# A change to a kernel

A Trainium2 kernel in Tile. Each change is traced through the code before it is run; then its result is given, and at the end why.

## The inputs

From the reference program:

~~~python
D_MODEL = 1024
BATCH = 1
SEQ = 512
DEPTH = 2
RW_HEADS = 8
RW_HEAD_DIM = 64
RW_WIDTH = RW_HEADS * RW_HEAD_DIM
RW_DECAY_RANK = 64
RW_ICLR_RANK = 64
RW_GATE_RANK = 128
RW_COLS = 3 * RW_WIDTH + RW_DECAY_RANK + RW_ICLR_RANK + RW_GATE_RANK
RW_GN_EPS = 64e-5
RET_HEADS = 4
RET_QK_DIM = 64
RET_V_DIM = 128
RET_QK_WIDTH = RET_HEADS * RET_QK_DIM
RET_V_WIDTH = RET_HEADS * RET_V_DIM
RET_COLS = 2 * RET_QK_WIDTH + 2 * RET_V_WIDTH
RET_CHUNK = 128
ROPE_BASE = 10000.0
SG_GROUPS = 4
SG_CHUNK = 128
SG_WIDTH = 512
SG_GROUP_DIM = SG_WIDTH // SG_GROUPS
SG_COLS = 2 * SG_WIDTH
N_BRANCH = 3
BRANCH_WIDTH = 512
GATE_COLS = N_BRANCH * D_MODEL
IN_COLS = RW_COLS + RET_COLS + SG_COLS + GATE_COLS
D_FF = 2816
CONV_WIDTH = 3
EPS = 1e-6
kernel_name = "hybrid_rwkv7_retention_sgu_gated_merge"
~~~

The reference program's inputs, by name, type and shape:

~~~text
x: float32 [1, 512, 1024]
norm1_g: float32 [2, 1024]
w_in: float32 [2, 1024, 7424]
rw_mu: float32 [2, 1792]
rw_w0: float32 [2, 512]
rw_w_up: float32 [2, 64, 512]
rw_a0: float32 [2, 512]
rw_a_up: float32 [2, 64, 512]
rw_g_up: float32 [2, 128, 512]
rw_k_k: float32 [2, 512]
rw_k_a: float32 [2, 512]
rw_r_k: float32 [2, 8, 64]
rw_lnx_g: float32 [2, 8, 64]
rw_lnx_b: float32 [2, 8, 64]
sg_ln_g: float32 [2, 512]
sg_ln_b: float32 [2, 512]
sg_w_s: float32 [2, 4, 128, 128]
sg_b: float32 [2, 4, 128]
w_branch: float32 [2, 3, 512, 1024]
w_out: float32 [2, 1024, 1024]
norm2_g: float32 [2, 1024]
ffn_w_up: float32 [2, 1024, 5632]
ffn_conv_w: float32 [2, 3, 5632]
ffn_conv_b: float32 [2, 5632]
ffn_w_down: float32 [2, 2816, 1024]
final_g: float32 [1024]
~~~

## The kernel

This version passes the check below. Parts that the changes do not touch are left out, as marked.

~~~python
import math
from contextlib import ExitStack, nullcontext, suppress
import numpy as np
import concourse.bass as bass
from concourse import mybir
F32 = mybir.dt.float32
F32R = mybir.dt.float32r
AF = mybir.ActivationFunctionType
ALU = mybir.AluOpType
AX = mybir.AxisListType
ADD, SUB, MUL, POW, MAX = ALU.add, ALU.subtract, ALU.mult, ALU.pow, ALU.max
L = 2
D = 1024
S = 512
NC = 4
NFF = 22
DFF = 2816
RWC, RETC, SGC = 1792, 1536, 1024
NU, NR, NFP = 31, 16, 39
# ... lines 20 to 28 stand in the diff
EXP_HALF = math.exp(-0.5)
PC = {}
_o = 0
for _n, _w in (("n1", 8), ("mu", 14), ("kk", 4), ("ka", 4), ("a0", 4), ("w0", 4), ("rk", 4), ("lg", 4), ("lb", 4),
               ("n2", 8), ("cw0", 44), ("cw1", 44), ("cw2", 44), ("cb", 44), ("sg", 4), ("sb", 4)):
    PC[_n] = _o
    _o += _w
# ... lines 36 to 42 left out
class Emit:
    def __init__(self, ctx, tc, a, plan=None):
        self.plan, self.used = plan, []
        self.raws, self.parts, self.nraw, self.npart = [], [], 0, 0
        self.pool, self.fp, self.pin, self.keep, self.turn = None, None, False, False, 4
# ... lines 48 to 53 left out
        self.sp = tp("sp", 2)
        self.pa = tp("pa", 4, space=bass.MemoryType.PSUM)
        self.ps = tp("ps", 4, space=bass.MemoryType.PSUM)
        self.dp = tp("dp", 1, space=bass.MemoryType.DRAM)
        self.cnt = 0
    def nm(self, s):
        self.cnt += 1
        return f"{s}_{self.cnt}"
    def u(self, shape=(128, 512), dt=F32, n="u"):
        return self.up.tile(list(shape), dt, name=self.nm(n), tag="u")
    def acc(self, shape=(128, 512)):
        return self.pa.tile(list(shape), F32, name=self.nm("acc"), tag="acc")
    def sm(self, shape=(128, 512)):
        return self.ps.tile(list(shape), F32, name=self.nm("sm"), tag="sm")
    def small(self, shape, n="s", bufs=None):
        kw = {} if bufs is None else {"bufs": bufs}
        return self.sp.tile(list(shape), F32, name=self.nm(n), tag=n, **kw)
    def rw(self, shape, n, bufs):
        return self.rwp.tile(list(shape), F32, name=self.nm(n), tag=n, bufs=bufs)
    def r(self, shape=(128, 512), dt=F32, n="r"):
        return self.rg.tile(list(shape), dt, name=self.nm(n), tag="r")
    def unit(self, name, l, i, c0, n=512):
        at = len(self.used)
        self.used.append((name, l, i, c0, n, self.pool))
        if self.plan is None:
            self.load(self.used[at])
            self.part(self.used[at])
            return self.parts.pop()
        assert self.plan[at] == self.used[at]
        done = 0
        while self.npart < len(self.plan):
            u = self.plan[self.npart]
            if u[5] == "p" and done > 1 and self.npart > at:
                break
            done += 1
            if self.npart > at and (self.npart - at > AHEAD[u[5]] or u[5] == "f" and self.fp is None):
                break
            while self.nraw < len(self.plan) and self.nraw < self.npart + (DEEP if self.plan[self.nraw][5] in ("q", "u") else NRAW):
                self.load(self.plan[self.nraw])
            self.part(u)
        return self.parts.pop(0)
    def kept(self, i):
        if self.keep:
# ... lines 97 to 110 stand in the diff
        else:
            hi, lo = [{"f": self.f, "r": self.r, "u": self.u, "p": self.u, "q": self.u}[pool](dt=F32R, n=t) for t in ("sh", "sl")]
        with self.tc.high_priority() if pool in (None, "p", "q") else nullcontext():
            self.kept(self.nc.scalar.copy(hi[:, :n], raw[:, :n]))
            self.kept(self.nc.vector.tensor_tensor(lo[:, :n], raw[:, :n], hi[:, :n], op=SUB))
        self.parts.append((hi, lo))
        self.npart += 1
    def split(self, src, al=None):
        al = al or self.u
        hi, lo = al(dt=F32R, n="hi"), al(dt=F32R, n="lo")
        self.nc.scalar.copy(hi, src)
        self.nc.vector.tensor_tensor(lo, src, hi, op=SUB)
        return hi, lo
    def mm3(self, ps, w, x, start, stop, **kw):
        (wh, wl), (xh, xl) = w, x
        def mm(*x, **y):
            i = self.nc.tensor.matmul(*x, **y, **kw)
            if self.pin:
                self.tc.keep_in_program_order(i)
        mm(ps, wh, xl, start=start, stop=False)
        mm(ps, wh, xh, start=False, stop=False)
        mm(ps, wl, xh, start=False, stop=stop)
    def matF(self, ps, w, xs):
        for _ in self.matFg(ps, w, xs):
            pass
    def matFg(self, ps, w, xs):
        K = len(xs)
        for k0 in range(0, K, 4):
            nk = min(4, K - k0)
            hi, lo = self.unit(*w[:3], w[3] + k0 * 128, nk * 128)
            for j in range(nk):
                k = k0 + j
                sl = slice(j * 128, j * 128 + 128)
# ... lines 144 to 146 left out
        ps = self.acc()
        self.matF(ps, ("wall", l, idx, 0), self.h)
        return ps
    def supK(self, l, idx):
        pss = [self.acc() for _ in range(NC)]
        for k in range(8):
            w = self.unit("wall", l, idx + k // 2, k % 2 * 512)
            xh, xl = self.h[k]
            for c in range(NC):
                cs = slice(c * 128, c * 128 + 128)
# ... lines 157 to 160 left out
    def supT(self, l, idx):
        w = []
        for cs in ((0, 1), (2, 3)):
            pss = [self.acc() for _ in cs]
            for k in range(8):
                if len(w) == k:
                    w.append(self.unit("wall", l, idx + k // 2, k % 2 * 512))
                xh, xl = self.h[k]
                for ps, c in zip(pss, cs):
                    self.mm3(ps, (xh[:, c * 128:c * 128 + 128], xl[:, c * 128:c * 128 + 128]), w[k], k == 0, k == 7)
                if cs[0] and k in (2, 5):
                    yield None, None
            for c in cs:
                yield c, pss[c % 2]
    def norm_z(self, st, xj, gname):
        g = self.p(gname, len(st["z"]))
        hi, lo = self.u(dt=F32R, n="hi"), self.u(dt=F32R, n="lo")
        if self.keep and not st["z"]:
            self.kept(self.nc.vector.tensor_scalar(hi, xj, g, None, op0=MUL))
        else:
            self.kept(self.nc.scalar.activation(hi, xj, AF.Copy, scale=g))
        self.kept(self.nc.vector.scalar_tensor_tensor(lo, xj, g, hi, op0=MUL, op1=SUB))
        st["z"].append((hi, lo))
    def norm_sq(self, st, xj):
        sq = self.u(n="sq")
        self.kept(self.nc.scalar.activation(sq, xj, AF.Square))
        if st["acc"] is not None:
            self.kept(self.nc.vector.tensor_tensor(sq, st["acc"], sq, op=ADD))
        st["acc"] = sq
    def turned(self, o, T, t, q):
        self.nc.vector.transpose(T.rearrange("p (f j d) -> p j f d", j=4, d=32), t.rearrange("p (j f d) -> p j f d", j=4, d=32))
        d = self.trip(T, q)
        for f in range(4):
            q.dma_start(o[32 * f:32 * f + 32, :].rearrange("d (a x) -> d a x", a=4), d[:, f * 128:f * 128 + 128].rearrange("(a d) x -> d a x", d=32))
    def trip(self, t, q):
        d = self.dp.tile([128, 512], F32, name=self.nm("tr"))
        q.dma_start(d, t)
        return d
# ... lines 199 to 218 stand in the diff
        nc = self.nc
        pt = self.sm((128, 4))
        for c in range(NC):
            self.tc.keep_in_program_order(nc.tensor.matmul(pt[:, c:c + 1], st["acc"][:, c * 128:c * 128 + 128], self.c("ones")[:, 0:1], start=True, stop=True))
        ms = self.small((128, 4), "ms")
        nc.vector.tensor_scalar(ms, pt, 1.0 / D, 1e-6, op0=MUL, op1=ADD)
        self.rsT = self.small((128, 4), "rs")
        nc.gpsimd.tensor_tensor(self.rsT, ms, self.c("mhalf")[:, 0:4], op=POW)
    def norm_rows(self):
        pb = self.sm()
        for c in range(NC):
            self.tc.keep_in_program_order(self.nc.tensor.transpose(pb[:, c * 128:c * 128 + 128], self.rsT[:, c:c + 1].to_broadcast([128, 128]), self.c("ident")))
        self.rsF = self.small((128, 512), "rsF", bufs=1)
        self.nc.scalar.copy(self.rsF, pb)
    def norm_bcast(self, st, cols):
        nc, po = self.nc, self.tc.keep_in_program_order
        hi, lo = st["sq"]
        pb = self.sm()
        po(nc.tensor.matmul(pb, self.ones, lo, start=True, stop=False))
        po(nc.tensor.matmul(pb, self.ones, hi, start=False, stop=True))
        rms = self.u(n="rms")
        nc.scalar.activation(rms, pb, AF.Sqrt, scale=1.0 / D, bias=self.c("eps"))
        self.rsF = self.small((128, 512), "rsF", bufs=1)
        for c in range(NC):
            cs = slice(c * 128, c * 128 + 128)
            nc.vector.reciprocal(self.rsF[:, cs], rms[:, cs])
# ... lines 245 to 250 left out
    def firstK(self, st):
        self.h, self.pin = st["z"], True
        pss = [self.acc() for _ in FIRST]
        for k in range(8):
            if k == 6:
                self.norm_stats(st)
            elif k == 7:
                self.norm_rows()
            hi, lo = self.unit("wk0", 0, k, 0)
            cs = [slice(i * 128, i * 128 + 128) for i in range(NC)]
            if k == 0:
                for w, x in ((hi, 0), (hi, 1), (lo, 0)):
                    for ps, s in zip(pss, cs):
                        self.tc.keep_in_program_order(self.nc.tensor.matmul(ps, w[:, s], self.h[0][x], start=w is hi and x == 0, stop=False))
                continue
            for ps, s in zip(pss, cs):
                self.mm3(ps, (hi[:, s], lo[:, s]), self.h[k], False, k == 7)
        self.pin = False
        return pss
    def firstF(self, l, ids, st, at):
        self.h = st["z"]
        pss = [self.acc() for _ in ids]
        gs = [self.matFg(ps, ("wall", l, i, 0), self.h) for ps, i in zip(pss, ids)]
        self.pin = True
        for i, g in enumerate(gs + gs):
            if i == at:
                self.norm_bcast(st, l and ids[0] == 12)
            next(g)
        self.pin = False
        return pss
    def c(self, n):
        i = list(CC).index(n)
        end = list(CC.values())[i + 1] if i + 1 < len(CC) else NCC
        return self.con[:, CC[n]:end]
    def p(self, n, j):
        return self.pc[:, PC[n] + j:PC[n] + j + 1]
# ... lines 287 to 293 stand in the diff
        V.memset(self.rst, 1.0)
        wu = self.acc()
        for i in range(5):
            nc.tensor.matmul(wu[:, 0:256], self.rst[:, 0:128], self.rst[:, 256:512], start=True, stop=True)
        st = self.norm_new()
        first = tc.tile_pool(name="x0", bufs=1)
        x0 = first.__enter__().tile([128, 520], F32, name="x0g", tag="x0g")
        self.pc = x0[:, 512:520]
        xs = [x0[:, 0:512]] + [self.u(n="x") for _ in range(7)]
        self.keep = True
        with tc.high_priority():
            for j in range(8):
                q, o, i = (nc.scalar, xs[j], a["xT"][:, j, :]) if j in (1, 3) else (nc.sync, xs[j], a["xT"][:, j, :])
                tc.keep_in_program_order(q.dma_start(*((o, i) if j else (x0, a["x0g"]))))
                if self.plan and j in (0, 1, 2):
                    self.load(self.plan[self.nraw], nc.sync if j else nc.scalar)
        tc.keep_in_program_order(nc.scalar.copy(self.small((128, 1), "ms"), self.rst[:, 0:1]))
        tc.keep_in_program_order(nc.scalar.copy(self.ones, self.rst[:, 0:128]))
        for step in "z0 w z1 w z2 w z3 s0 s1 w z4 s2 z5 s3 w c z6 s4 w z7 s5 s6 s7 w w".split():
            if step == "w":
                if self.plan:
                    if self.nraw == self.npart:
                        self.load(self.plan[self.nraw])
                    self.part(self.plan[self.npart])
            elif step == "c":
                g1 = self.pc
                self.load_pc(0)
                tc.keep_in_program_order(nc.scalar.dma_start(self.con, a["con"]))
                self.pc, g1 = g1, self.pc
            elif step[0] == "z":
                self.norm_z(st, xs[int(step[1])], "n1")
            else:
                self.norm_sq(st, xs[int(step[1])])
        self.keep, self.pc = False, g1
        first.__exit__(None, None, None)
        xd = [a["xT"][:, j, :] for j in range(8)]
        for l in range(L):
            mg = self.mixer(l, st)
            st = self.norm_new()
            x = self.wout(l, mg, xd, st)
            st["sq"] = self.split(st["acc"])
            act = self.ffn_up(l, st, x if l == L - 1 else None)
            if l == L - 1:
# ... lines 337 to 343 stand in the diff
    def load_pc(self, l):
        self.pc = self.sp.tile([128, NPC], F32, name=self.nm("pc"), tag="pc")
        self.tc.keep_in_program_order(self.nc.scalar.dma_start(self.pc, self.a["pcols"][l]))
    def mixer(self, l, nst):
        self.pool = None
        with self.tc.tile_pool(name=f"rw{l}", bufs=1) as rp:
# ... lines 350 to 352 left out
        for _ in self.filler:
# ... lines 354 to 357 left out
        with self.tc.high_priority():
# ... lines 359 to 366 left out
            self.qk.append(self.f(n="qkT"))
            self.turned(self.qk[c], self.f(n="qkt"), self.ro[c], self.nc.gpsimd)
        self.wsp = self.split(self.ws.rearrange("p g i -> p (g i)"), self.f)
        for step in (sg, sg, out, sg, out, sg, None, out, sg, out, sg):
            next(step) if step else self.sgu_bias()
        yrw, ysg, mg, out, m2 = self.yrw, [], [], [], 0
# ... lines 373 to 380 stand in the diff
            elif step == "H":
                self.ret_heads()
            elif step == "U":
                next(rest), next(rest)
            elif step == "Y":
                yret = self.ret_out()
            elif step == "0":
                mg.append(self.merge(l, 0, len(mg), yrw))
            elif step == "2":
                mg[m2] = self.merge(l, 2, m2, ysg, mg[m2])
                m2 += 1
            else:
                out.append(self.split(self.merge(l, 1, len(out), yret, mg[len(out)], self.nc.vector), self.f))
# ... lines 394 to 399 left out
    def gates(self, l):
        self.gd = {}
        for br in range(3):
            for m in range(8):
                pg = self.acc()
                g = self.matFg(pg, ("wall", l, 34 + br * 8 + m, 0), self.h)
                next(g)
                yield
                next(g)
                t = self.u(n="gth")
                self.nc.vector.tensor_tensor(t, pg, self.rsF, op=MUL)
                self.nc.scalar.activation(t, t, AF.Tanh, scale=0.5)
                d = self.dp.tile([128, 512], F32, name=self.nm("gd"))
# ... lines 413 to 415 left out
    def fill(self, n, pin=False):
        self.pin = pin
        for _ in range(n):
            next(self.filler, None)
        self.pin = False
    def f(self, shape=(128, 512), dt=F32, n="a"):
        return self.fp.tile(list(shape), dt, name=self.nm(n), tag="a")
    def rwkv(self, l, nst):
        nc, V, A, a = self.nc, self.nc.vector, self.nc.scalar, self.a
        T, P = nc.tensor, nc.gpsimd
# ... lines 426 to 428 left out
        po = self.tc.keep_in_program_order if l == 0 else lambda i: i
# ... lines 430 to 459 left out
        for i in range(2):
# ... lines 461 to 467 left out
            hi, lo = self.u(dt=F32R, n="hi"), self.u(dt=F32R, n="lo")
# ... lines 469 to 473 left out
        xb, U, St = [self.rwp.tile([128, 4, 64], F32, name=self.nm(n)) for n in ("XB", "U", "S")]
        hv, po = [slice(0, 64), slice(64, 128)], self.tc.keep_in_program_order
        X, Y, BK, Vf, bv = [], [], [], [], []
# ... lines 477 to 481 left out
        def prep(m):
            k, r, v = kc[m], rc[m], Vf[m]
            ms = slice(m * 128, m * 128 + 128)
# ... lines 485 to 563 left out
        A.activation(gd, gd, AF.Tanh, scale=0.5)
        V.tensor_scalar(gd, gd, 0.5, 0.5, op0=MUL, op1=ADD)
# ... lines 566 to 587 left out
        for b in range(4):
            q, R, O = b % 2, slice(32 * b, 32 * b + 32), slice(32 * (b ^ 1), 32 * (b ^ 1) + 32)
            A.copy(sw[R], pr[O, :, q::2])
            V.tensor_tensor(n2[R], pr[R, :, q::2], sw[R], op=ADD)
# ... lines 592 to 600 left out
        def mm(o, l, r, start=False):
            po(T.matmul(o, l, r, start=start, stop=True, skip_group_check=True))
        while back:
            po(A.copy(*back.pop(0)))
        self.fill(1, True)
        self.fill(FILL[2], True)
        Q = self.sm((128, 2, 4, 64))
        for m, h in mh:
            mm(Q[hv[h], 1, m, :], Y[m][hv[1 - h], 0, 0:64], vop(hv[1 - h], m, 0), m == 0)
        for c in range(8):
# ... lines 611 to 614 left out
            for i in range(2):
                if back and c > 1:
                    po(A.copy(*back.pop(0)))
                if c < 2:
                    bturn(2 * c + i, 1)
            P1 = self.sm((128, 2, 4, 64))
            for m, h in mh if c else ():
# ... lines 622 to 627 stand in the diff
                for h in range(2):
                    m, o = i % 4, 1 - h
                    if c < 7 and i < 4:
                        mm(Q[hv[h], 0, m, :], BK[m][hv[o], c, 1, :], vop(hv[o], m, c), m == 0)
                    elif c < 7:
                        mm(Q[hv[h], 1, m, :], Y[m][hv[o], c + 1, 0:64], vop(hv[o], m, c + 1))
                    if i < 4:
                        mm(P1[hv[h], 1, m, :], GB[hv[h], 8 * m + c, 0:64], xb[hv[h], m, :], c == m == 0)
                    else:
                        mm(P1[hv[o], 0, m, :], Y[m][hv[o], c, 64:128], vop(hv[o], m, c))
            A.copy(U, P1[:, 1])
            self.fill(FILL[2], True)
            for m, h in mh:
                mm(P1[hv[1 - h], 0, m, :], GB[hv[h], 8 * m + c, 64:128], U[hv[h], m, :])
                if c < 7:
                    mm(Q[hv[h], 0, m, :], BK[m][hv[h], c, 0, :], U[hv[h], m, :])
            if c < 7:
                f = F[:, :, c:c + 1].to_broadcast([128, 4, 64])
                if c == 0:
                    V.tensor_tensor(St, Q[:, 0], f, op=MUL)
# ... lines 648 to 653 stand in the diff
                A.copy(y[yr].rearrange("p (m h d) -> p m h d", h=2, d=64)[:, :, h, :], py[hv[1 - h]])
            if c % 2 == 0:
                continue
            h8 = lambda t: t.rearrange("p (h d) -> p h d", d=64)
            s1 = self.small((128, 8), "s1")
            V.tensor_reduce(s1, h8(y), axis=AX.X, op=ADD)
            V.tensor_scalar(s1, s1, 1.0 / 64, None, op0=MUL)
            V.tensor_tensor(h8(y), h8(y), s1.unsqueeze(2).to_broadcast([128, 8, 64]), op=SUB)
            sq = self.r(n="ysq")
            A.activation(sq, y, AF.Square)
            s2 = self.small((128, 8), "s2")
            V.tensor_reduce(s2, h8(sq), axis=AX.X, op=ADD)
            V.tensor_scalar(s2, s2, 1.0 / 64, 64e-5, op0=MUL, op1=ADD)
# ... lines 667 to 673 left out
    def rwkv_out(self, l, yT, bv, gd):
        nc, V, A, T, a = self.nc, self.nc.vector, self.nc.scalar, self.nc.tensor, self.a
        gw, gx = self.split(self.gup, self.f), self.split(gd, self.f)
        self.yrw = []
        for m in range(4):
            ms = slice(m * 128, m * 128 + 128)
            t = self.f(n="yF")
            for c in range(NC):
                q = lambda x: x.rearrange("p (a d) -> p a d", d=32)
                A.activation(q(t[:, 128 * c:128 * c + 128]), yT[c].rearrange("p (a j d) -> p a j d", j=4, d=32)[:, :, m, :], AF.Identity, scale=self.p("lg", m), bias=self.p("lb", m))
            V.tensor_tensor(t, t, bv[m], op=ADD)
            pg = self.sm()
            self.mm3(pg, (gw[0][:, ms], gw[1][:, ms]), gx, True, True)
# ... lines 687 to 689 left out
    def solve(self, G, n2, then):
        V, A, T = self.nc.vector, self.nc.scalar, self.nc.tensor
        flat = lambda t: t.rearrange("p t s -> p (t s)")
        po = self.tc.keep_in_program_order
# ... lines 694 to 714 left out
        V.tensor_tensor(NS, NS, nu.unsqueeze(1).to_broadcast([128, 32, 32]), op=MUL)
# ... lines 716 to 721 left out
        V.tensor_tensor(TS, TS, nu.unsqueeze(2).to_broadcast([128, 32, 32]), op=MUL)
# ... lines 723 to 726 left out
        lo = [slice(64 * h, 64 * h + 32) for h in range(2)]
        hi = [slice(64 * h + 32, 64 * h + 64) for h in range(2)]
# ... lines 729 to 752 left out
    def ret_proj(self, l):
        nc, V, A, a = self.nc, self.nc.vector, self.nc.scalar, self.a
# ... lines 755 to 766 left out
        for c, ps in enumerate(pss):
# ... lines 768 to 771 left out
        for i, out in ((18, self.vt), (22, self.yg)):
# ... lines 773 to 781 left out
            for c, ps in enumerate(pss):
                t = self.u(n="vt")
                A.activation(t, ps, AF.Identity, scale=self.rsT[:, c:c + 1])
                if i == 22:
                    th = self.u(n="sth")
# ... lines 787 to 795 left out
    def rotate(self, l, qs, tabs):
        nc, V, a, po = self.nc, self.nc.vector, self.a, self.tc.keep_in_program_order
        for c in range(NC):
            s = qs.pop(0)
            tab = tabs[c // 2]
            src = s.rearrange("p (h e d) -> p h e d", e=2, d=32)
# ... lines 802 to 814 left out
        A, V = self.nc.scalar, self.nc.vector
# ... lines 816 to 829 left out
    def ret_pair(self, read=(), score=(), state=()):
        nc, V, A, T, po = self.nc, self.nc.vector, self.nc.scalar, self.nc.tensor, self.tc.keep_in_program_order
        hv, hd = [slice(0, 64), slice(64, 128)], [(j, h) for j in range(2) for h in range(2)]
        X, Z = [[self.sm((128, 2, 2, 128)) for _ in range(2)] if cs else None for cs in (read, score)]
# ... lines 834 to 873 left out
        for k, c in enumerate(read):
            y, g = ys[k].rearrange("p j h e -> p (j h) e"), self.yg[c]
            sq = self.u((128, 4, 128), n="rsq")
# ... lines 877 to 894 left out
        nc, V, A, a = self.nc, self.nc.vector, self.nc.scalar, self.a
        self.vg = []
        for c, ps in self.supT(l, 30):
# ... lines 898 to 925 left out
    def sgu_bias(self):
        nc, V = self.nc, self.nc.vector
        bs = self.bs
        pb = self.sm((128, 4, 128))
        for i in (1, 0):
            nc.tensor.matmul(pb, self.ones, self.wsp[i], start=i == 1, stop=i == 0)
        for g in range(4):
            V.scalar_tensor_tensor(bs[:, g, :], pb[:, g, :], self.p("sb", g), bs[:, g, :], op0=MUL, op1=ADD)
    def sgu_out(self, g):
        V, T = self.nc.vector, self.nc.tensor
        pm = self.sm((128, 4, 128))
        for c in range(NC):
            self.tc.keep_in_program_order(T.matmul(pm[:, c, :], self.vg[c][:, g * 128:g * 128 + 128], self.ws[:, g, :], start=True, stop=True))
        t = self.u((128, 4, 128), n="sgm")
        V.scalar_tensor_tensor(t, pm, self.p("sg", g), self.bs[:, g, :].unsqueeze(1).to_broadcast([128, 4, 128]), op0=MUL, op1=ADD)
        t2 = t.rearrange("p c i -> p (c i)")
        V.tensor_tensor(t2, t2, self.ug[g], op=MUL)
        return self.split(t2, self.f)
    def merge(self, l, br, m, y, sum=None, add=None):
# ... lines 945 to 947 left out
        ps = self.acc()
        self.matF(ps, ("wall", l, 58 + br * 4 + m // 2, m % 2 * 512), y)
        nc.vector.scalar_tensor_tensor(t, t, 1.0, ps, op0=ADD, op1=MUL)
        if sum is None:
            return t
        (add or nc.gpsimd).tensor_tensor(sum, sum, t, op=ADD)
        return sum
    def wout(self, l, mg, xd, st):
# ... lines 956 to 962 stand in the diff
            V.scalar_tensor_tensor(xi, ps, 0.5, xi, op0=MUL, op1=ADD)
            out.append(xi)
            self.norm_z(st, xi, "n2")
            self.norm_sq(st, xi)
        return out
    def ffn_up(self, l, st, x):
        nc, V, A = self.nc, self.nc.vector, self.nc.scalar
        nt = [0]
        self.xt = []
        def at(**kw):
            nt[0] += 1
            return (self.f if nt[0] <= NFP else self.r)(dt=F32R, n="ah")
        act, pair = [], []
        first = self.firstF(l, (78, 79, 80), st, 3)
        if l == 0:
            self.fpre = [[self.f(n="pre") for _ in range(4)] for _ in range(4)]
        for i in range(NFF):
            if l == 0 and i % 2 == 0 and 2 <= i <= 10:
                self.presum(l, "f", i)
            if x and i % 2 == 1 and i < 17:
                o = self.r(n="xt")
# ... lines 984 to 994 stand in the diff
                t = self.u(n="cv")
                A.activation(t, u, AF.Identity, scale=self.p("cw2", j), bias=self.p("cb", j))
                V.scalar_tensor_tensor(t[:, 1:], u[:, :511], self.p("cw1", j), t[:, 1:], op0=MUL, op1=ADD)
                V.scalar_tensor_tensor(t[:, 2:], u[:, :510], self.p("cw0", j), t[:, 2:], op0=MUL, op1=ADD)
                cs.append(t)
            g, v = cs
# ... lines 1001 to 1045 stand in the diff
        fg = [self.u(n="fg") for _ in range(2)]
        ss, bias = self.small((128, NC), "fss", 1), self.small((128, NC), "fbi", 1)
# ... lines 1048 to 1055 stand in the diff
        def fetch(src, n):
            o = self.u(n="sp")
            po(nc.sync.dma_start(o[:, :n], src[:, :n]))
            return o, n
        def both(o, n):
            hi, lo = self.f(dt=F32R, n="hi"), self.f(dt=F32R, n="lo")
            po(A.copy(hi[:, :n], o[:, :n]))
            po(V.tensor_tensor(lo[:, :n], o[:, :n], hi[:, :n], op=SUB))
            return hi, lo
        def side(i):
            if i % 4 == 1 and i // 4 < Q:
                raws.append(fetch(act[i // 4][2], 512))
            if i % 8 == 3 and i // 8 < 5:
                raws.append(fetch(act[i // 4 + 1][3], 512))
            if i == 42:
                raws.append(fetch(act[Q - 1][3], 256))
            if i >= 8 and i % 4 == 0:
                ab.append(both(*raws.pop(0)))
            if i >= 10 and i % 8 == 2 and len(s4) < 5:
                s4.append(both(*raws.pop(0)))
        def half(ps):
            t = self.u(n="e")
            po(A.activation(t, ps, AF.Copy, scale=0.5))
            return t
        def addx(ps, h, c):
            y = self.r(n="v")
            for j in range(4):
                v = lambda t: t[:, 128 * j:128 * j + 128].rearrange("p (a d) -> p a d", d=32)
                x = self.xt[4 * h + j][:, c]
                V.scalar_tensor_tensor(v(y), v(ps), 0.5, x, op0=MUL, op1=ADD)
            return y
        def plus(y, ps, z):
            return V.scalar_tensor_tensor(y, ps, 0.5, z, op0=MUL, op1=ADD)
        def square(y, s):
            return A.activation(self.u(n="sq")[:, 0:y.shape[1]], y, AF.Square, accum_out=s)
# ... lines 1091 to 1096 left out
        self.pool, ab, s4, e1, f0, raws, n = "q", [], [], [], [], [], 0
        for q in range(Q):
            self.keep = q > 1
            s, t = act[q][:2]
            for p in (7, 5, 6, 4) if q < Q - 1 else (6, 7, 5, 4):
# ... lines 1102 to 1104 left out
                x, at = {7: (t, 0), 5: (s, 0), 6: (s, 256), 4: (t, 256)}[p]
# ... lines 1106 to 1148 left out
        def post(i):
            r, at = i % 2, i // 2
            if at < 1:
                plus(f0[r], out[1][r], f0[r])
            elif i < 6:
                y = v[1 + r, at - 1]
                V.tensor_tensor(y, y, f0[at - 1], op=ADD)
                square(y, s1[at - 1] if r else ss[:, 1 + at:2 + at])
            elif i == 7:
                for c in range(2):
                    V.tensor_scalar(bias[:, 2 + c:3 + c], ss[:, 2 + c:3 + c], 1.0 / D, 1e-6, op0=MUL, op1=ADD)
            elif i == 8:
                for c in range(2):
                    rs.append(self.small((128, 1), "frs", 4))
                    A.activation(rs[c], s1[c], AF.Sqrt, scale=1.0 / D, bias=bias[:, 2 + c:3 + c])
            elif i == 10:
                for c in range(2):
                    V.reciprocal(rs[c], rs[c])
            elif 10 < i < 15:
                c, h = (i - 11) // 2, (i - 11) % 2
                y = v[1 + h, c]
                V.scalar_tensor_tensor(y, y, rs[c], fg[h], op0=MUL, op1=MUL)
                nc.gpsimd.dma_start(self.a["out"][2 + c, :, 512 * h:512 * h + 512], y)
# ... lines 1172 to 1218 left out
def _constants():
# ... lines 1220 to 1237 left out
    cs = np.stack([np.cos(ang.astype(np.float64)), np.sin(ang.astype(np.float64))], 0)
# ... lines 1239 to 1243 left out
def _chunks(w):
    K, N = w.shape
    return w.reshape(K // 128, 128, N // 128, 128).transpose(2, 1, 0, 3).reshape(N // 128, 128, K)
def _tblock(w):
    return w.reshape(4, 2, 128, 512).transpose(0, 2, 1, 3).reshape(4, 128, 1024)
def _cols(v):
    return v.reshape(-1, 128).T
def _layout(i):
    wall, pcols = [], []
    for l in range(L):
# ... lines 1254 to 1256 left out
        parts = [_chunks(w[:, :RWC])]
        for j in range(3):
            parts.append(_tblock(w[:, RWC + 512 * j:RWC + 512 * j + 512]))
        parts.append(_chunks(w[:, b:b + 512]))
        parts.append(_tblock(w[:, b + 512:b + 1024]))
        parts.append(_chunks(w[:, gate0:]))
        for j in range(3):
            parts.append(_chunks(i["w_branch"][l, j]).reshape(4, 2, 128, 512).transpose(0, 2, 1, 3).reshape(4, 128, 1024))
        parts.append(_chunks(i["w_out"][l]))
        parts.append(_chunks(i["ffn_w_up"][l]).reshape(2, NFF, 128, 1024).transpose(1, 0, 2, 3).reshape(2 * NFF, 128, 1024))
        wall.append(np.concatenate(parts, 0))
        c = {"n1": i["norm1_g"][l], "mu": i["rw_mu"][l], "kk": i["rw_k_k"][l], "ka": i["rw_k_a"][l], "a0": i["rw_a0"][l], "w0": i["rw_w0"][l],
             "rk": i["rw_r_k"][l], "lg": i["rw_lnx_g"][l], "lb": i["rw_lnx_b"][l], "n2": i["norm2_g"][l],
             "cw0": i["ffn_conv_w"][l, 0], "cw1": i["ffn_conv_w"][l, 1], "cw2": i["ffn_conv_w"][l, 2],
             "cb": i["ffn_conv_b"][l], "sg": i["sg_ln_g"][l], "sb": i["sg_ln_b"][l]}
        pcols.append(np.concatenate([_cols(c[n]) for n in PC], 1))
    con, rot = _constants()
    return {
        "xT": i["x"][0].T.reshape(8, 128, S).transpose(1, 0, 2),
# ... lines 1276 to 1283 stand in the diff
    }
class _Noted(Exception):
    pass
def kernel(**inputs):
    import concourse.bacc as _bacc
    import concourse.tile as _tile
    from concourse.bass_utils import run_bass_kernel_spmd as _run
    arrays = {n: np.ascontiguousarray(v) for n, v in _layout({n: np.asarray(v) for n, v in inputs.items()}).items()}
    plan = None
    for last in (False, True):
        nc = _bacc.Bacc("TRN2", target_bir_lowering=False, num_devices=1)
        args = {n: nc.dram_tensor(n, v.shape, F32, kind="ExternalInput").ap() for n, v in arrays.items()}
        args["out"] = nc.dram_tensor("out", (NC, 128, D), F32, kind="ExternalOutput").ap()
# ... lines 1297 to 1304 left out
    return np.ascontiguousarray(y.reshape(1, S, D))
~~~

## The check

Each version is built for the chip and then run in the instruction-level simulator with its race detector on. The run must end, and the outputs must be finite and agree with the reference within bounds. A version can fail by a data race, a semaphore race, a deadlock, NaN or inf, wrong values, a read of memory that it has not written, or a refusal by the build. The simulator fills memory that was never written with NaN and refuses most reads of bytes that still belong to an earlier tile. Tile gives a tile its slot at its first write; tiles of one tag take their slots in the order in which the code first writes them, while other ready work may be reordered; a deadlock over slots is found when the kernel is built. The race detector takes semaphore waits and drains, with what follows from them, as order. Queue order serves between TensorE's matmuls and transposes, except in the row-tile case below; on another engine it does not order a compute instruction's write after an earlier compute instruction's read, whatever the distance. It also counts as data races, when nothing orders them, two engines on one PSUM bank and 32-partition quadrant, reads included; two matmuls from different row tiles of one tiling mode into one bank and quadrant; and two Pool instructions in which different Q7 cores both read or both write the same 16 partitions, the cores being counted from each operand's start partition. A wait on an engine's compute instruction covers its earlier compute instructions. Most reads of SBUF or PSUM bytes last written under another tensor's name are refused, padding included.

## Change 1, to the kernel above

~~~diff
--- before.py
+++ after.py
@@ -20,9 +20,12 @@
 FIRST = (12, 4, 0, 8)
 FILL = (36, 2, 1)
 KEPT = 6
-PRE = {(0, "f", 2): 0, (0, "f", 4): 1, (0, "f", 6): 2, (0, "f", 8): 3, (0, "d", 0): 4, (0, "d", 1): 5, (0, "d", 2): 6, (0, "d", 3): 7,
-       (0, "d", 4): 8, (0, "d", 5): 9, (0, "d", 6): 10}
-SEQ = "0 H G G 0 S 0 U U G G 0 S 0 0 S 2 2 Y 0 0 2 1 2 1 2 1 2 1 2 1 2 1 1 1"
+PRE = {(0, "m", 0): (0, 3), (0, "m", 1): (0, 4), (0, "m", 2): (0, 5), (0, "m", 3): (0, 6),
+       (0, "f", 2): (0, 7), (0, "f", 4): (0, 8), (0, "f", 6): (0, 9), (0, "f", 8): (0, 10),
+       (0, "d", 4): (1, 0), (0, "d", 10): (1, 1), (1, "m", 0): (1, 5), (1, "m", 1): (1, 7), (1, "m", 2): (1, 9)}
+RSUM = {(0, 0): (0, 0), (0, 2): (0, 1), (0, 4): (0, 2), (1, 0): (1, 2), (1, 2): (1, 3), (1, 4): (1, 10)}
+NOW = ((1, 4), (1, 6), (1, 8))
+SEQ = "0 H G G 0 S 0 U U G G 0 S 0 0 S 2 2 Y 0 P 0 2 P 1 2 1 P 2 1 2 P 1 2 1 P 2 1 1 1"
 NRAW = 3
 AHEAD = {None: 2, "p": 4, "r": 3, "f": 3, "u": 5, "q": 4}
 DEEP = 6
@@ -97,14 +100,34 @@
             self.tc.keep_in_program_order(i)
     def load(self, u, queue=None):
         name, l, i, c0, n, _ = u
+        if name == "tnow":
+            self.raws.append((l, *i))
+            self.nraw += 1
+            if (l, i[0]) not in self.now:
+                self.fetch4(l, i[0], queue)
+            return
         raw = self.u(n="wr") if u[5] in ("q", "u") and self.nraw % 2 else self.wp.tile([128, 512], F32, name=self.nm("wr"), tag="wr", bufs=NRAW)
-        src = self.tsum[i] if name == "tsum" else self.a[name][l, i]
+        src = self.tsum[l, *i] if name == "tsum" else self.a[name][l, i]
         with self.tc.high_priority():
             self.kept((queue or self.nc.sync).dma_start(raw[:, :n], src[:, c0:c0 + n]))
         self.raws.append(raw)
         self.nraw += 1
+    def raw4(self, l, q, i):
+        return self.a["wdt"][l, 2 * q + i // 2][:, i % 2 * 512:i % 2 * 512 + 512]
+    def fetch4(self, l, q, queue):
+        b = self.now[l, q] = [self.u(n="now") for _ in range(4)]
+        with self.tc.high_priority():
+            for i in (1, 3, 0, 2):
+                self.kept((queue or self.nc.sync).dma_start(b[i], self.raw4(l, q, i)))
+    def sum4(self, b, p):
+        o, i, op = {7: (3, 1, SUB), 5: (1, 0, SUB), 6: (0, 3, ADD), 4: (2, 0, SUB)}[p]
+        return b[o], self.nc.vector.tensor_tensor(b[o], b[o], b[i], op=op)
     def part(self, u):
         raw, n, pool = self.raws.pop(0), u[4], u[5]
+        if type(raw) is tuple:
+            with self.tc.high_priority():
+                raw, i = self.sum4(self.now[raw[:2]], raw[2])
+                self.kept(i)
         self.turn = (self.turn + 1) % 5 if pool in ("p", "q") else 4
         if pool is None or self.turn < 3:
             hi, lo = [self.wp.tile([128, 512], F32R, name=self.nm(t), tag=t, bufs=3) for t in ("wh", "wl")]
@@ -199,20 +222,30 @@
     def presum(self, l, stage, m):
         if self.pre:
             q, b = self.pre.pop()
-            V = self.nc.vector
-            V.tensor_tensor(b[3], b[3], b[1], op=SUB)
-            V.tensor_tensor(b[1], b[1], b[0], op=SUB)
-            V.tensor_tensor(b[0], b[0], b[3], op=ADD)
-            V.tensor_tensor(b[2], b[2], b[0], op=SUB)
-            for p, t in zip((7, 5, 6, 4), (b[3], b[1], b[0], b[2])):
-                self.tsum[q, p] = self.dp.tile([128, 512], F32, name=self.nm("ts"))
-                self.nc.gpsimd.dma_start(self.tsum[q, p], t)
+            for p in (7, 5, 6, 4):
+                self.keep4(q, p, self.sum4(b, p)[0])
         q = PRE.get((l, stage, m))
         if q is not None:
             b = self.fpre.pop(0) if stage == "f" else [self.u(n="pre") for _ in range(4)]
             for i, t in enumerate(b):
-                self.nc.gpsimd.dma_start(t, self.a["wdt"][0, 2 * q + i // 2][:, i % 2 * 512:i % 2 * 512 + 512])
+                self.nc.gpsimd.dma_start(t, self.raw4(*q, i))
             self.pre.append((q, b))
+    def keep4(self, q, p, t):
+        self.tsum[*q, p] = self.dp.tile([128, 512], F32, name=self.nm("ts"))
+        self.nc.gpsimd.dma_start(self.tsum[*q, p], t)
+    def rsum(self, l, c, at):
+        if at and (l, c) in RSUM:
+            t = [self.rw((128, 2, 512), "cs", 3) for _ in range(2)]
+            q, b = RSUM[l, c], [t[i // 2][:, i % 2, :] for i in range(4)]
+            for i in range(4):
+                self.nc.gpsimd.dma_start(b[i], self.raw4(*q, i))
+            self.rs4 = q, b
+        elif (l, c - 2 + at) in RSUM:
+            q, b = self.rs4
+            for p in ((7, 5) if at else (6, 4)):
+                t, i = self.sum4(b, p)
+                self.tc.keep_in_program_order(i)
+                self.keep4(q, p, t)
     def norm_new(self):
         return {"z": [], "acc": None}
     def norm_stats(self, st):
@@ -287,7 +320,7 @@
     def run(self):
         nc, tc, a, V = self.nc, self.tc, self.a, self.nc.vector
         self.con = self.cp.tile([128, NCC], F32, name="con")
-        self.pre, self.tsum = [], {}
+        self.pre, self.tsum, self.now = [], {}, {}
         self.rst = self.cp.tile([128, 512], F32, name="rst")
         self.bonesR = self.cp.tile([128, 128], F32R, name="bonesR")
         self.ones = self.cp.tile([128, 128], F32R, name="ones")
@@ -337,7 +370,7 @@
                 self.last(act)
             else:
                 st = self.norm_new()
-                x, xd = self.ffn_down(l, act, x, st)
+                xd = self.down(act, x, st)
                 st["sq"] = self.split(st["acc"])
             self.rp.__exit__(None, None, None)
             self.fp = None
@@ -373,8 +406,11 @@
         self.pool = "r"
         rest = self.sgu_u(l, range(2, 4))
         rows = iter([((), (0, 1), (0, 1, 2)), ((0, 1), (2, 3)), ((2, 3),)])
+        ip = iter(range(8))
         for step in SEQ.split():
-            if step == "S":
+            if step == "P":
+                self.presum(l, "m", next(ip))
+            elif step == "S":
                 self.ret_pair(*next(rows))
             elif step == "G":
                 ysg.append(self.sgu_out(len(ysg)))
@@ -622,6 +658,7 @@
                 mm(P1[hv[1 - h], 0, m, :], X[m][hv[h], c, 64:128], St[hv[h], m, :], m == 0)
                 mm(Q[hv[h], 1, m, :], X[m][hv[h], c, 0:64], St[hv[h], m, :])
             V.tensor_copy(xb, Q[:, 1])
+            self.rsum(l, c, 0)
             self.fill(FILL[2], True)
             Q = self.sm((128, 2, 4, 64)) if c < 7 else None
             for i in (0, 4, 5, 6, 7, 1, 2, 3):
@@ -648,6 +685,7 @@
                 else:
                     V.tensor_tensor(St, St, Q[:, 0], op=ADD)
                     po(V.tensor_tensor(St, St, f, op=MUL))
+                self.rsum(l, c, 1)
             py = P1[:, 0]
             yr = hv[c % 2]
             for h in range(2):
@@ -956,7 +994,7 @@
         nc, V = self.nc, self.nc.vector
         out = []
         for m in range(8):
-            xi = self.u(n="xi")
+            xi = (self.u if l else self.r)(n="xi")
             nc.sync.dma_start(xi, xd[m])
             ps = self.acc()
             self.matF(ps, ("wall", l, 70 + m, 0), mg)
@@ -984,11 +1022,11 @@
                 self.turned(o, self.r(n="xT"), x[i // 2], nc.gpsimd)
                 self.xt.append(o.rearrange("p (a c d) -> p c a d", c=4, d=32))
             cs = []
-            self.keep = l == L - 1 and i > 1
+            self.keep = i > 1
             for j in (i, NFF + i):
                 ps = first.pop(0) if first else self.colF(l, 78 + 2 * i + (j >= NFF))
                 if pair:
-                    act.append(self.halves(*pair, i // 2 - 1, at))
+                    act.append(self.halves(l, *pair, i // 2 - 1, at))
                     pair = []
                 u = self.u(n="fu")
                 V.tensor_tensor(u, ps, self.rsF, op=MUL)
@@ -1001,45 +1039,159 @@
             th = self.u(n="fth")
             A.activation(th, g, AF.Silu)
             V.scalar_tensor_tensor(th, th, 2.0, v, op0=MUL, op1=MUL)
-            if l < L - 1:
-                act.append(self.split(th, at))
-            elif i % 2 == 0:
+            if i % 2 == 0:
                 even = th
             else:
                 pair = [even, th]
         self.keep = False
         if pair:
-            act.append(self.halves(*pair, NFF // 2 - 1, at))
+            act.append(self.halves(l, *pair, NFF // 2 - 1, at))
         return act
-    def halves(self, a, b, q, at):
-        V, P, h = self.nc.vector, self.nc.gpsimd, [slice(0, 256), slice(256, 512)]
+    def halves(self, l, a, b, q, at):
+        A, V, P, h = self.nc.scalar, self.nc.vector, self.nc.gpsimd, [slice(0, 256), slice(256, 512)]
         s, d = [self.wp.tile([128, 512], F32, name=self.nm(t), tag=t, bufs=3) for t in ("wh", "wl")]
         ab = self.dp.tile([128, 512], F32, name=self.nm("ab"))
         if q % 2 == 0:
             self.s4 = self.dp.tile([128, 512], F32, name=self.nm("s4"))
-        P.dma_start(ab[:, h[0]], a[:, h[0]])
-        P.dma_start(ab[:, h[1]], b[:, h[0]])
+        if l:
+            P.dma_start(ab[:, h[0]], a[:, h[0]])
+            P.dma_start(ab[:, h[1]], b[:, h[0]])
+        else:
+            sp = at(), at()
+            for x, k in zip((a, b), h):
+                A.copy(sp[0][:, k], x[:, h[0]])
+                V.tensor_tensor(sp[1][:, k], x[:, h[0]], sp[0][:, k], op=SUB)
         V.tensor_tensor(s[:, h[0]], a[:, h[1]], b[:, h[1]], op=ADD)
         V.tensor_tensor(s[:, h[1]], s[:, h[0]], a[:, h[0]], op=SUB)
         V.tensor_tensor(d[:, h[0]], b[:, h[0]], s[:, h[1]], op=SUB)
         P.dma_start(self.s4[:, h[q % 2]], d[:, h[0]])
         V.tensor_tensor(b[:, h[0]], a[:, h[0]], a[:, h[1]], op=SUB)
+        if not l:
+            P.dma_start(ab, b)
+            return self.split(s, at), sp, ab, self.s4
         return self.split(s, at), self.split(b, at), ab, self.s4
-    def ffn_down(self, l, act, x, st):
-        nc, V = self.nc, self.nc.vector
-        self.load_pc(l + 1)
-        xd = []
-        for m in range(8):
-            ps = self.acc()
-            self.matF(ps, ("wdn", l, m, 0), act)
-            V.scalar_tensor_tensor(x[m], ps, 0.5, x[m], op0=MUL, op1=ADD)
-            self.norm_z(st, x[m], "n1")
-            self.norm_sq(st, x[m])
-            d = self.dp.tile([128, 512], F32, name=self.nm("xd"))
-            nc.gpsimd.dma_start(d, x[m])
-            xd.append(d)
-            self.presum(l, "d", m)
-        return x, xd
+    def down(self, act, x, st):
+        nc, V, A, P, po = self.nc, self.nc.vector, self.nc.scalar, self.nc.gpsimd, self.tc.keep_in_program_order
+        self.load_pc(1)
+        Q, H, N = NFF // 2, [slice(0, 256), slice(256, 512)], {}
+        self.pin, self.pool = True, "q"
+        t, s4, xd = [], [], [self.dp.tile([128, 512], F32, name=self.nm("xd")) for _ in range(8)]
+        z = [None] * 8
+        def fetch(src, n, lst):
+            o = self.u(n="sp")
+            po(nc.sync.dma_start(o[:, :n], src[:, :n]))
+            lst.append((o, n))
+        def both(lst, k):
+            o, n = lst[k]
+            hi, lo = self.f(dt=F32R, n="hi"), self.f(dt=F32R, n="lo")
+            po(A.copy(hi[:, :n], o[:, :n]))
+            po(V.tensor_tensor(lo[:, :n], o[:, :n], hi[:, :n], op=SUB))
+            lst[k] = hi, lo
+        def side(n):
+            if 0 <= n - 20 < Q:
+                fetch(act[n - 20][2], 512, t)
+            if 0 <= n - 24 < Q:
+                both(t, n - 24)
+            if n >= 45 and n % 3 == 0 and n <= 60:
+                k = n // 3 - 15
+                fetch(act[2 * k][3], 512 if k < 5 else 256, s4)
+            if n >= 50 and n % 3 == 2 and n <= 65:
+                both(s4, n // 3 - 16)
+        def half(ps):
+            o = self.u(n="e")
+            A.activation(o, ps, AF.Copy, scale=0.5)
+            return o
+        def plus(y, ps, c=0.5):
+            V.scalar_tensor_tensor(y, ps, c, y, op0=MUL, op1=ADD)
+        def add(v, ps, f, h, j, i, c):
+            k = 256 * i
+            V.scalar_tensor_tensor(v[:, k:k + 256], ps[:, k:k + 256], c, x[4 * f + 2 * j + i][:, H[h]], op0=MUL, op1=ADD)
+        def norm(v, f, h, j, i):
+            m, o = 4 * f + 2 * j + i, v[f, h, j][:, 256 * i:256 * i + 256]
+            if z[m] is None:
+                z[m] = self.u(dt=F32R, n="hi"), self.u(dt=F32R, n="lo")
+            g = self.p("n1", m)
+            A.activation(z[m][0][:, H[h]], o, AF.Copy, scale=g)
+            V.scalar_tensor_tensor(z[m][1][:, H[h]], o, g, z[m][0][:, H[h]], op0=MUL, op1=SUB)
+            P.dma_start(xd[m][:, H[h]], o)
+        acc = {}
+        def square(v, f, h, j):
+            sq = self.f(n="sq")
+            A.activation(sq, v[f, h, j], AF.Square)
+            if h in acc:
+                V.tensor_tensor(sq, acc[h], sq, op=ADD)
+            acc[h] = sq
+        v, e = {}, {}
+        st["acc"] = self.u(n="sq")
+        def total(h):
+            V.tensor_tensor(st["acc"][:, H[h]], acc[h][:, H[0]], acc[h][:, H[1]], op=ADD)
+        def post(n):
+            ph, q = n // Q, n % Q
+            if ph in (1, 2, 4) and q in (1, 2):
+                e[ph, q - 1] = half(ps["AB"[ph > 1]][q - 1] if ph < 4 else ps["B"][q - 1])
+            if ph == 3:
+                if q in (1, 3):
+                    v[0, 0, q // 2] = self.u(n="v")
+                if q in (1, 2, 3, 4):
+                    j, i = divmod(q - 1, 2)
+                    add(v[0, 0, j], ps["A"][j], 0, 0, j, i, 0.5)
+                elif q in (5, 6, 7, 8):
+                    norm(v, 0, 0, *divmod(q - 5, 2))
+                elif q > 8:
+                    square(v, 0, 0, q - 9)
+            elif ph == 4 and q > 2:
+                for f, h, j in {3: ((1, 1, 0),), 4: ((1, 1, 1),), 5: ((1, 0, 0),), 6: ((1, 0, 1),), 7: ((0, 1, 0),), 8: ((0, 1, 1),)}.get(q, ()):
+                    v[f, h, j] = self.f(n="v")
+                    for i in range(2):
+                        add(v[f, h, j], e[1, j], f, h, j, i, 1.0)
+                if q > 8:
+                    plus(v[1, 0, q - 9], e[2, q - 9], 1.0)
+            elif ph == 5:
+                if q < 2:
+                    plus(v[1, 1, q], e[4, q], 1.0)
+                elif q < 4:
+                    plus(v[1, 1, q - 2], ps["C"][q - 2])
+                elif q < 8:
+                    norm(v, 1, 1, *divmod(q - 4, 2))
+                elif q < 10:
+                    square(v, 1, 1, q - 8)
+            elif ph == 6:
+                if q < 2:
+                    plus(v[0, 1, q], ps["B"][q])
+                elif q < 6:
+                    norm(v, 0, 1, *divmod(q - 2, 2))
+                elif q < 8:
+                    square(v, 0, 1, q - 6)
+                elif q == 8:
+                    total(1)
+        ps = {}
+        for k, p in enumerate((1, 6, 2, 7, 5, 4, 3)):
+            b = {1: "A", 2: "A", 6: "B", 7: "B", 4: "B", 5: "C", 3: "C"}[p]
+            first = b not in ps
+            if first:
+                ps[b] = [(self.sm if b == "C" else self.acc)() for _ in range(2)]
+            for q in range(Q):
+                n = Q * k + q
+                self.keep = n > 1
+                w = self.unit("tsum", 0, (q, p), 0) if p > 3 else self.unit("wdt", 0, 2 * q + (p > 1), 512 * (p == 3))
+                side(n)
+                xs, at = {1: (act[q][1], 0), 2: (act[q][1], 256), 6: (act[q][0], 256), 5: (act[q][0], 0)}.get(p) or (
+                    (t[q], 256 * (p == 4)) if p > 3 else (s4[q // 2], q % 2 * 256))
+                for j in range(4):
+                    ms, o = slice(128 * j, 128 * j + 128), ps[b][j // 2][:, 256 * (j % 2):256 * (j % 2) + 256]
+                    self.mm3(o, (w[0][:, ms], w[1][:, ms]), (xs[0][:, at:at + 256], xs[1][:, at:at + 256]), first and q == 0 and j % 2 == 0, q == Q - 1, skip_group_check=True)
+                post(n)
+                if n < 22:
+                    self.presum(0, "d", n)
+        for j in range(2):
+            plus(v[1, 0, j], ps["C"][j])
+            for i in range(2):
+                norm(v, 1, 0, j, i)
+            square(v, 1, 0, j)
+        total(0)
+        st["z"] = z
+        self.pin = self.keep = False
+        return xd
     def last(self, act):
         nc, V, A, P, po = self.nc, self.nc.vector, self.nc.scalar, self.nc.gpsimd, self.tc.keep_in_program_order
         Q, H = NFF // 2, [slice(0, 512), slice(512, 1024)]
@@ -1048,8 +1200,8 @@
         self.pin = True
         def unit(p, q):
             if p > 3:
-                return self.unit("tsum", 0, (q, p), 0)
-            return self.unit("wdt", 0, 2 * q + (p > 1), 512 * (p == 3))
+                return self.unit("tnow" if (1, q) in NOW else "tsum", 1, (q, p), 0)
+            return self.unit("wdt", 1, 2 * q + (p > 1), 512 * (p == 3))
         def prod(ps, x, at, r, w, first, end, **kw):
             cs = slice(at + 128 * r, at + 128 * r + 128)
             self.mm3(ps, (x[0][:, cs], x[1][:, cs]), w, first, end, **kw)
@@ -1276,8 +1428,8 @@
         "x0g": np.concatenate([i["x"][0].T[:128], _cols(i["norm1_g"][0])], 1),
         "con": con, "rot": rot,
         "wk0": np.concatenate([wall[0][j].reshape(1, 128, 8, 128) for j in FIRST], 0).transpose(2, 1, 0, 3).reshape(1, 8, 128, 512),
-        "wall": np.stack(wall), "wdn": np.stack([_chunks(w) for w in i["ffn_w_down"][:L - 1]]),
-        "wdt": i["ffn_w_down"][L - 1:].reshape(1, NFF, 128, D), "fgr": i["final_g"][None], "pcols": np.stack(pcols),
+        "wall": np.stack(wall),
+        "wdt": i["ffn_w_down"].reshape(L, NFF, 128, D), "fgr": i["final_g"][None], "pcols": np.stack(pcols),
         "wua": np.stack([np.concatenate([i[n]] * 2, 1) for n in ("rw_w_up", "rw_a_up")], 1), "gup": i["rw_g_up"],
         "sgb": i["sg_b"].reshape(L, 512),
         "sgw": i["sg_w_s"].transpose(0, 3, 1, 2),
~~~

### Trace

1. The diff, hunk by hunk.
 - Constants: the values of `PRE` become (layer, chunk). `RSUM` and `NOW` are added, and `SEQ` gains five `P` steps. `NU, NR, NFP = 31, 16, 39` stays.
 - `load`/`part`: a "tnow" unit brings four u tiles and sums them in place.
 - `presum`, `keep4`, `rsum`: weight sums go to DRAM through tag "pre" or tag "cs" (bufs 3).
 - `mixer` and `rwkv`: calls to `presum` and `rsum`.
 - `wout`: for l = 0, `xi` comes from the r pool.
 - `ffn_up`: both layers now pair their chunks. `halves` gains an l = 0 form.
 - `down` replaces `ffn_down`: seven products, banks A and B (acc tag) and C (sm tag), and f tiles for `t`, `s4`, `v`, `sq`.
 - `last`, `_layout`: layer index 1, and `wdt` holds both layers.

2. Does every "tsum" key exist before it is loaded? For layer 0, `RSUM` gives chunks 0, 1, 2, "m" gives 3 to 6 and "f" gives 7 to 10. Chunk 10 is fetched at i = 8 and stored by the `presum` call at i = 10. For layer 1, "d" gives 0 and 1, `RSUM` gives 2, 3, 10, "m" gives 5, 7, 9 and `NOW` gives 4, 6, 8. The five `P` steps let m = 3 be stored at m = 4. The `0`, `1`, `2` steps of `SEQ` keep their order. All 22 sets are covered.

3. Is the split load and sum in `rsum` in the right order? For (0, 0): at c = 0 the four loads. At c = 1 with at = 1, key (0, 0) gives (7, 5). At c = 2 with at = 0, key (0, 0) gives (6, 4). Then c = 2 with at = 1 loads the next chunk. For key (l, 4) the last sums come at c = 6. `sum4` needs the order 7, 5, 6, 4 and gets it. In `last` the "tnow" chunks 4, 6, 8 are below Q-1, so their order is also 7, 5, 6, 4. The other uses of tag "cs" are left out.

4. Is the algebra right? With W00, W01, W10, W11, the sums are 7: W11-W01, 5: W01-W00, 6: W00+W11-W01, 4: W10 minus that, which is the negated last factor. `halves` gives S1 = a1+b1, S2 = S1-a0, S4 = b0-S2, S3 = a0-a1. In `down`, p = 1 and 2 read `sp` at 0 and 256, 6 and 5 read `s` at 256 and 0, and 7 and 4 read the fetched `b` at 0 and 256. Output (0,0) is A = P1+P2. Output (1,1) is e1 + e4 (P6+P7) + C (P5). Output (0,1) is e1 + B (P6+P7 with the negative product added). Output (1,0) is e1 + e2 + C (P5+P3). Each matches the seven-product identity, and the 0.5 undoes the doubled `th`.

5. Do the banks accumulate correctly? Two 256-column outputs share one 2 KiB bank. `first and q == 0 and j % 2 == 0` puts `start` on the first matmul of the bank only. By the Trainium skill's PSUM page that clears the bank's bits, so j odd overwrites on its first write and then adds. B restarts at k = 3 and k = 5 with start False, so it keeps adding. The partial B is read at n = 23, 24 and n = 45, 46, while A and C are being filled. `pin` keeps TensorE's order. This closes.

6. How many f slots do the acts take? In `halves` with l = 0, `sp = at(), at()` comes before `self.split(s, at)`. Pair q thus takes counts 4q+1, 4q+2 for `sp` and 4q+3, 4q+4 for `s`. With `nt[0] <= NFP`, counts 1 to 39 are f: `sp` of pairs 0 to 9 (20 tiles), and `s` of pairs 0 to 8 plus the hi of pair 9 (19 tiles). Pair 10 and one lo are in r. So 39 f tiles are live when `down` starts.

7. When do they fall free? `sp[q]` is last read by p = 2, k = 2, n = 22+q. `s[q]` is read by p = 6 (k = 1) and last by p = 5, k = 4, n = 44+q. So before n = 44 only the 20 f tiles of `sp` are released.

8. What is asked for in that span? `both(t, n - 24)` runs for n = 24 to 34, two f tiles each: 22 tiles. `t[q]` is read by p = 7 at n = 33+q and again by p = 4 at n = 55+q, so no `t` is released before n = 55. After n = 33, `t[0]` to `t[9]` hold the 20 freed slots and `s` holds 19, making 39. At n = 34 `t[10]` asks for slots 40 and 41.

9. Can `t[10]` wait? Its first reader is the p = 7 matmul of q = 10 at n = 43. The next f release is the matmul of n = 44 on `s[0]`. Both are pinned in program order on TensorE. So the copy of `t[10]` waits for n = 44, n = 44 stands behind n = 43, and n = 43 waits for `t[10]`. With 39 slots this is a cycle that no schedule avoids. Could other f tiles be gone by then to help? The `fpre` tiles are consumed by i = 10 and are already outside the 39.

10. Is the pool 39 deep? The line that opens `self.fp` is left out. The printed lines give `NU, NR, NFP` together, beside the pools u, r and f, and `at` sends exactly `NFP` tiles to f and the surplus to r. That reads as the pool's size. A depth of 41 or more would let `t[10]` through, with the `sq` tiles of n = 42, 43 able to wait without holding TensorE.

11. The remaining places, briefly. The r pool holds 8 `xi` and 5 acts, under 16. The u pool near the end holds 16 `z` tiles, one sum, and about ten for weights and fetches, under 31. `st["acc"]` gets its slot only at `total(1)`, and `total(0)` fills the other half before `split`. The `xd` halves are written by DMA before layer 1 loads them. These close.

12. Weighing: algebra, accumulation bits and sum keys close. The one open place is the f pool in `down`: 41 live tiles are needed before the first `s` release at n = 44, against a constant of 39. If that is the pool's depth, the build should find a slot deadlock on every schedule. The unseen pool line leaves a real chance of a pass.

Verdict before the run: it deadlocks (chance of passing: 40 in 100).

### Result

The version deadlocked.

~~~text
DeadlockException: Deadlock detected!
Tile hi_1861_8563 (needed by I-8565, InstTensorCopy from kernel.py::1087) is waiting for a slot of tag 'a' of pool 'ff0' (bufs=39); all of that tag's slots are held by ah_1219_5806, ah_1220_5807, ah_1268_6019, ah_1269_6020, ah_1318_6233, ah_1319_6234, ah_1367_6446, ah_1368_6447, ah_1417_6656, ah_1418_6657, ah_1462_6853, ah_1463_6854, ah_1508_7051, ah_1509_7052, ah_1553_7248, ah_1554_7249, ah_1599_7446, ah_1600_7447, ah_1644_7643, hi_1804_8329, hi_1811_8355, hi_1817_8379, hi_1823_8403, hi_1829_8427, hi_1835_8451, hi_1841_8475, hi_1846_8497, hi_1851_8519, hi_1856_8541, lo_1805_8330, lo_1812_8356 [cut]
If the tiles on a line above must be live at the same time, raise bufs= for their tag or give some of them another tag.
  line 1449, in kernel: with suppress(_Noted), _tile.TileContext(nc, schedule_with_timeline_sim=True) as tc, ExitStack() as ctx:
~~~

## Trying a fix

Steps 8 and 9 found it. The message names `hi_1861_8563`, needed by the `A.copy` in `both` (I-8565), and settles step 10: pool `ff0` has bufs=39. The holder list is cut, but shows the `ah` and `hi`/`lo` tiles. `t[10]` needs two slots outside tag "a".

~~~diff
--- before.py
+++ after.py
@@ -1084,5 +1084,6 @@
         def both(lst, k):
             o, n = lst[k]
-            hi, lo = self.f(dt=F32R, n="hi"), self.f(dt=F32R, n="lo")
+            al = self.r if lst is t and k == Q - 1 else self.f
+            hi, lo = al(dt=F32R, n="hi"), al(dt=F32R, n="lo")
             po(A.copy(hi[:, :n], o[:, :n]))
             po(V.tensor_tensor(lo[:, :n], o[:, :n], hi[:, :n], op=SUB))
~~~

Tag "r" holds eight `xi` and five acts; `sp[10]` leaves it after n = 32, so `t[10]` raises no peak. The `sq` tiles of n = 42 and 43 may wait for n = 44 unpinned, and later f demand stays behind the releases. The u pool counts about 27 of a likely 31. Layer 1 and the race check, not reached before, remain the risk. Chance of passing: 72 in 100.

The patched version passed the check.

The run confirms that `t[10]` in r breaks the cycle and that layer 1 and the race check pass, though the patched version was not run on a chip. The patch cures the fault and keeps the whole change. It gives up two r slots from n = 34 to n = 65. Both `sq` tiles, of n = 42 and 43, stay in the full f tag and wait for n = 44, where `s[0]` frees two slots. The u total remains an estimate.

## Why change 1 failed

Tiles that must be live together need as many slots of their tag, since a tile gets its slot at its first write and keeps it until its last reader. The message's closing advice says the same. The old `ffn_down` was safe because it only read the acts that `ffn_up` had left: its printed lines put no new tile into the f tag, so a full tag held nothing up. Its weight units come from the r pool, since `mixer` sets `self.pool = "r"` and nothing changes it before `ffn_down`; 39 acts filled the f tag until the last of its eight products and that version passes, which agrees that those units were not in it.

On a chip. The build stops while the instructions are being ordered, so no program exists and nothing reaches a chip.

The trace in hindsight. The forecast was right, and by the real cause. Steps 6 to 9 decided it, and step 10's depth, inferred from `NFP`, is confirmed. Step 10 also held that the `sq` tiles could wait without holding TensorE. The patched version leaves them in f and passes, which agrees. Step 1 has two slips that do not touch the verdict: there is no tag "pre", since `n="pre"` only names tiles that `u` puts under tag "u" and `f` under tag "a", and the two `v[0, 0, ...]` tiles come from `self.u`, not from f. Step 3's other uses of tag "cs" and step 11's r and u pools rest on left-out lines; the patched version's pass shows that they fit.

To carry over. When tiles of one tag stay live across instructions kept in order, count the live tiles and compare each request that finds the tag full with the next release: if the instruction that makes the release must come after one that needs the requested tile, the tag must have slots for both, or one of them must go to another tag.
